# A change to a kernel

A Trainium2 kernel in Tile. Each change is traced through the code before it is run; then its result is given, and at the end why.

## The inputs

From the reference program:

~~~python
D_MODEL = 2048
BATCH = 1
SEQ = 256
DEPTH = 2
HEAD_DIM = 128
N_HEADS = D_MODEL // HEAD_DIM
MIX_WIDTH = N_HEADS * HEAD_DIM
A_HEADS = N_HEADS // 2
A_KV_HEADS = max(1, A_HEADS // 4)
A_GROUP = A_HEADS // A_KV_HEADS
A_Q = A_HEADS * HEAD_DIM
A_KV = A_KV_HEADS * HEAD_DIM
B_HEADS = N_HEADS - A_HEADS
B_QK_DIM = HEAD_DIM // 2
B_V_DIM = HEAD_DIM
B_QK2 = B_HEADS * 2 * B_QK_DIM
B_V = B_HEADS * B_V_DIM
GATE_EVEN = A_Q + B_V
IN_EVEN = A_Q + 2 * A_KV + 2 * B_QK2 + B_V + GATE_EVEN
C_HEADS = N_HEADS
C_WIDTH = C_HEADS * HEAD_DIM
C_PATTERNS = ((128, 1), (512, 4), (2048, 16))
IN_ODD = 4 * C_WIDTH
GRID_W = 64
ROPE_THETA = 10000.0
ROPE_PAIRS = HEAD_DIM // 4
Q_BLOCK = 128
NORM_EPS = 1e-6
SUBLN_EPS = 1e-5
NEG_INF = -1e30
kernel_name = 'hybrid_gqa_diff_dilated_encoder'
_drawn_inputs = setup_inputs
def setup_inputs(seed: int = 0) -> dict:
    key = jax.random.key(seed)
    ks = jax.random.split(key, 16)
    n_even = (DEPTH + 1) // 2
    n_odd = DEPTH // 2
    f32 = jnp.float32
    def gain(k, shape):
        return 1.0 + 0.02 * jax.random.normal(k, shape, f32)
    return {
        'x': jax.random.normal(ks[0], (BATCH, SEQ, D_MODEL), f32),
        'ln_even_g': gain(ks[1], (n_even, D_MODEL)),
        'w_in_even': jax.random.normal(ks[2], (n_even, D_MODEL, IN_EVEN), f32) * D_MODEL ** -0.5,
        'a_q_norm_g': gain(ks[3], (n_even, HEAD_DIM)),
        'a_k_norm_g': gain(ks[4], (n_even, HEAD_DIM)),
        'b_lambda_q1': 0.1 * jax.random.normal(ks[5], (n_even, B_QK_DIM), f32),
        'b_lambda_k1': 0.1 * jax.random.normal(ks[6], (n_even, B_QK_DIM), f32),
        'b_lambda_q2': 0.1 * jax.random.normal(ks[7], (n_even, B_QK_DIM), f32),
        'b_lambda_k2': 0.1 * jax.random.normal(ks[8], (n_even, B_QK_DIM), f32),
        'b_subln_g': gain(ks[9], (n_even, B_V_DIM)),
        'w_out_even': jax.random.normal(ks[10], (n_even, MIX_WIDTH, D_MODEL), f32) * MIX_WIDTH ** -0.5,
        'ln_odd_g': gain(ks[11], (n_odd, D_MODEL)),
        'w_in_odd': jax.random.normal(ks[12], (n_odd, D_MODEL, IN_ODD), f32) * D_MODEL ** -0.5,
        'w_out_odd': jax.random.normal(ks[13], (n_odd, C_WIDTH, D_MODEL), f32) * C_WIDTH ** -0.5,
        'final_norm_g': gain(ks[14], (D_MODEL,)),
    }
def setup_inputs(seed=0):
    import zlib
    import numpy as np
    out = dict(_drawn_inputs(seed))
    spreads = {}
    factors = {'ln_even_g': 4.059,
     'a_q_norm_g': 8.0,
     'a_k_norm_g': 8.0,
     'b_lambda_q1': 8.0,
     'b_lambda_q2': 2.794,
     'b_lambda_k2': 4.288,
     'b_subln_g': 7.581,
     'ln_odd_g': 8.0,
     'final_norm_g': 2.785}
    for name, (base, spread) in spreads.items():
        noise = np.random.default_rng([zlib.crc32(name.encode()), seed]).standard_normal(out[name].shape)
        drawn = base * np.exp(spread * noise) if base else spread * noise
        out[name] = __import__('jax').numpy.asarray(drawn.astype(out[name].dtype))
    for name, factor in factors.items():
        out[name] = (out[name] * factor).astype(out[name].dtype)
    return out
~~~

## The kernel

This version passes the check below.

~~~python
import math
from contextlib import ExitStack, nullcontext
import numpy as np
import concourse.bass as bass
import concourse.tile as tile
from concourse import mybir
from concourse.masks import make_identity
F32 = mybir.dt.float32
F32R = mybir.dt.float32r
AF = mybir.ActivationFunctionType
ALU = mybir.AluOpType
AX = mybir.AxisListType
PSUM = bass.MemoryType.PSUM
P = 128
D = 2048
S = 256
HD = 128
NK = D // P
NT = S // P
A_KV0 = 1024
B_Q0 = 1536
B_K0 = 2560
B_V0 = 3584
GATE_E = 4608
GRID_W = 64
ROPE_PAIRS = HD // 4
ROPE_THETA = 10000.0
C_PATTERNS = ((128, 1), (512, 4), (2048, 16))
NORM_EPS = 1e-6
SUBLN_EPS = 1e-5
NEG_INF = -1e30
WARM = 10
CHUNKS = ((0, 512), (512, 512), (1024, 512), (1536, 256), (1792, 256))
LAMBDA_INIT = 0.8 - 0.6 * math.exp(0.0)
def shape_constants():
    f = np.float32
    pos = np.arange(S)
    rows = (pos // GRID_W).astype(f)
    cols = (pos % GRID_W).astype(f)
    inv = (f(ROPE_THETA) ** (-np.arange(ROPE_PAIRS, dtype=f) / f(ROPE_PAIRS))).astype(f)
    ar, ac = rows[:, None] * inv[None], cols[:, None] * inv[None]
    cr, sr, cc, sc = np.cos(ar), np.sin(ar), np.cos(ac), np.sin(ac)
    ct = np.concatenate([cr, cr, cc, cc], 1).astype(f)
    st = np.concatenate([-sr, sr, -sc, sc], 1).astype(f)
    rope = np.stack([ct, st], 1).reshape(NT, P, 2, HD).transpose(1, 0, 2, 3)
    dist = np.abs(pos[:, None] - pos[None, :])
    count = np.zeros((S, S), np.int64)
    for window, dil in C_PATTERNS:
        half = window // (2 * dil)
        count += (dist % dil == 0) & (dist // dil <= half)
    mask = np.where(count > 0, np.log(np.maximum(count, 1)), NEG_INF).astype(f)
    geo = np.stack([dist.astype(f), mask], 0).reshape(2, NT, P, S).transpose(2, 0, 1, 3)
    return np.ascontiguousarray(rope), np.ascontiguousarray(geo)
def job_columns(name):
    if name == "even":
        cols = [(A_KV0, 512)]
        for g in range(4):
            c = g * 256
            cols += [(c, 256), (GATE_E + c, 256), (GATE_E + 1024 + c, 256), (B_Q0 + c, 256), (B_K0 + c, 256), (B_V0 + c, 256)]
        return cols
    if name == "odd":
        return [(i * D + g * 256, 256) for g in range(8) for i in (3, 0, 1, 2)]
    return list(CHUNKS)
def blocked(w, name):
    parts = []
    for c0, wd in job_columns(name):
        b = w[:, c0:c0 + wd].reshape(-1, 1024 // wd, P, wd).transpose(0, 2, 1, 3)
        parts.append(b.reshape(-1, P, 1024))
    return np.concatenate(parts, 0)
def block_index(name):
    where, n = {}, 0
    for c0, wd in job_columns(name):
        where[c0] = n
        n += D * wd // (P * 1024)
    return where
def trunk(ctx, tc, x, xt, w_even, w_oe, w_odd, w_oo, gain_cols, rows, final_g, rope_c, geo_c, out):
    nc = tc.nc
    x2 = x[0]
    out2 = out[0]
    w_even, w_oe, w_odd, w_oo = ((w, block_index(n)) for w, n in
                                 ((w_even, "even"), (w_oe, "out"), (w_odd, "odd"), (w_oo, "out")))
    const = ctx.enter_context(tc.tile_pool(name="const", bufs=1))
    keep = ctx.enter_context(tc.tile_pool(name="keep", bufs=1))
    wpool = ctx.enter_context(tc.tile_pool(name="wpool", bufs=3))
    acts = ctx.enter_context(tc.tile_pool(name="acts", bufs=16))
    heads = ctx.enter_context(tc.tile_pool(name="heads", bufs=2))
    work = ctx.enter_context(tc.tile_pool(name="work", bufs=2))
    small = ctx.enter_context(tc.tile_pool(name="small", bufs=4))
    acc = ctx.enter_context(tc.tile_pool(name="acc", bufs=4, space=PSUM))
    att = ctx.enter_context(tc.tile_pool(name="att", bufs=4, space=PSUM))
    V, A, G, T = nc.vector, nc.scalar, nc.gpsimd, nc.tensor
    def f(ap):
        return ap.bitcast(F32)
    tok = keep.tile([P, NT, D], F32, name="tok")
    gcol = const.tile([P, 2 * NK + 1], F32, name="gcol")
    A.dma_start(gcol, gain_cols)
    ones = const.tile([P, P], F32, name="ones")
    G.memset(ones, 1.0)
    ident = const.tile([P, P], F32, name="ident")
    make_identity(nc, ident)
    nhalf = const.tile([P, 8], F32, name="nhalf")
    G.memset(nhalf, -0.5)
    idle = att.tile([P, 512], F32, tag="att", name="idle")
    for _ in range(WARM):
        T.matmul(idle[:, :P], ones, ones, start=True, stop=True)
    loads, splits = [], []
    def wgroup(wb, c0, wd, kg, into=None, pieces=1):
        w, where = wb
        kn = 1024 // wd
        raw = wpool.tile([P, 1024], F32, tag="raw", name="raw")
        if into is None:
            hi = wpool.tile([P, kn, wd], F32R, tag="hi", name="hi")
            lo = wpool.tile([P, kn, wd], F32R, tag="lo", name="lo")
        else:
            hi, lo = into
        rv = raw.rearrange("p (k c) -> p k c", k=kn)
        n = kn // pieces
        for i in range(pieces):
            ks = slice(i * n, (i + 1) * n)
            cs = slice(i * n * wd, (i + 1) * n * wd)
            loads.append(nc.sync.dma_start(raw[:, cs], w[where[c0] + kg][:, cs]))
            with tc.high_priority():
                A.activation(hi[:, ks], rv[:, ks], AF.Copy)
                splits.append(V.tensor_sub(lo[:, ks], rv[:, ks], f(hi[:, ks])))
        return hi, lo
    def mm3(ps, ah, al, bh, bl, start, stop):
        T.matmul(ps, ah, bh, start=start, stop=False)
        T.matmul(ps, ah, bl, start=False, stop=False)
        T.matmul(ps, al, bh, start=False, stop=stop)
    def job_t(w, c0, wd, a, before=None):
        kn = 1024 // wd
        ps = [acc.tile([P, 512], F32, tag="acc", name=f"acc_t{t}")[:, :wd] for t in range(NT)]
        for kg in range(NK // kn):
            if before:
                before(kg)
            hi, lo = wgroup(w, c0, wd, kg, pieces=2 if before and kg == 0 and wd == 512 else 1)
            for t in range(NT):
                for kk in range(kn):
                    k = kg * kn + kk
                    ts = slice(t * P, (t + 1) * P)
                    mm3(ps[t], a[k][:, 0, ts], a[k][:, 1, ts], hi[:, kk], lo[:, kk], k == 0, k == NK - 1)
        return ps
    def job_e(w, c0, wd, a):
        kn = 1024 // wd
        ps = [acc.tile([P, 512], F32, tag="acc", name=f"acc_e{b}")[:, :S] for b in range(wd // P)]
        for kg in range(NK // kn):
            hi, lo = wgroup(w, c0, wd, kg)
            for b in range(wd // P):
                for kk in range(kn):
                    k = kg * kn + kk
                    bs = slice(b * P, (b + 1) * P)
                    mm3(ps[b], hi[:, kk, bs], lo[:, kk, bs], a[k][:, 0], a[k][:, 1], k == 0, k == NK - 1)
        return ps
    gsub = const.tile([P, 1], F32, name="gsub")
    V.tensor_scalar_mul(gsub, gcol[:, 2 * NK:2 * NK + 1], 1.0 - LAMBDA_INIT)
    UG = 4
    ug = [acts.tile([P, UG, 2, S], F32R, tag="u", name="u", bufs=NK // UG) for _ in range(NK // UG)]
    u = [ug[k // UG][:, k % UG] for k in range(NK)]
    def make_u(k, src, gain):
        A.activation(u[k][:, 0], src, AF.Copy, scale=gain)
        V.scalar_tensor_tensor(u[k][:, 1], src, gain, f(u[k][:, 0]), op0=ALU.mult, op1=ALU.subtract)
    def rsqrt_mean(ss, n, eps, width, tag="r"):
        r = small.tile([P, 8], F32, tag=tag, name=tag, bufs=2)[:, :width]
        V.tensor_scalar(r, ss, 1.0 / n, eps, op0=ALU.mult, op1=ALU.add)
        G.tensor_tensor(r, r, nhalf[:, :width], op=ALU.pow)
        return r
    def square_sum(part, src):
        sq = work.tile([P, 512], F32, tag="sq", name="sq", bufs=1)[:, :src.shape[-1]]
        A.activation(sq, src, AF.Square, accum_out=part)
    def token_stats(parts, scale):
        ss = small.tile([P, NT], F32, tag="ss", name="ss")
        V.reduce_sum(ss, parts, axis=AX.X)
        rstd = small.tile([P, NT], F32, tag="rstd", name="rstd", bufs=2)
        V.tensor_copy(rstd, rsqrt_mean(ss, D, NORM_EPS, NT))
        rs = small.tile([P, NT], F32, tag="rs", name="rs", bufs=2)
        V.tensor_scalar_mul(rs, rstd, scale)
        ps = att.tile([P, 512], F32, tag="att", name="bps")
        for t in range(NT):
            diag = work.tile([P, S], F32, tag="yf", name="diag")[:, :P]
            V.tensor_scalar_mul(diag, ident, rstd[:, t:t + 1])
            T.matmul(ps[:, t * P:(t + 1) * P], ones, diag, start=True, stop=True)
        bc = heads.tile([P, S], F32, tag="bc", name="bc", bufs=1)
        V.tensor_copy(bc, ps[:, :S])
        return rstd, rs, bc
    def split(hi, lo, src):
        A.activation(hi, src, AF.Copy)
        V.tensor_sub(lo, src, f(hi))
    def evac_q(ps, n=2):
        t = heads.tile([P, 2, 2, S], F32R, tag="q", name="q", bufs=2)
        for b in range(n):
            split(t[:, b, 0], t[:, b, 1], ps[b])
        return t
    def evac_k(ps, bc):
        t = heads.tile([P, 2, 2, S], F32R, tag="k", name="k", bufs=2)
        kf = work.tile([P, 2, S], F32, tag="kf", name="kf")
        for b in range(2):
            V.tensor_mul(kf[:, b], ps[b], bc)
        split(t[:, :, 0], t[:, :, 1], kf)
        return t
    def evac_q64(ps):
        t = heads.tile([P, 2, 2, S], F32R, tag="q", name="q", bufs=2)
        for b in range(2):
            for j in range(2):
                js, other = slice(64 * j, 64 * j + 64), slice(64 - 64 * j, 128 - 64 * j)
                A.activation(t[js, b, j], ps[b][js], AF.Copy)
                V.tensor_sub(t[other, b, j], ps[b][js], f(t[js, b, j]))
        return t
    def evac_k64(ps, bc):
        kh = heads.tile([P, 2, 2, S], F32R, tag="k", name="kh", bufs=2)
        kl = heads.tile([P, 2, 2, S], F32R, tag="k", name="kl", bufs=2)
        for j in range(2):
            js = slice(64 * j, 64 * j + 64)
            kd = work.tile([P, 2, S], F32, tag="kf", name="kd")
            for b in range(2):
                for i in range(2):
                    V.tensor_mul(kd[64 * i:64 * i + 64, b], ps[b][js], bc[js])
            split(kh[:, :, j], kl[:, :, j], kd)
        return kh, kl
    def evac_v(ps, rstd, c0=0, wd=256, tag="v"):
        v = heads.tile([P, NT, 2, 256], F32R, tag=tag, name=tag, bufs=1 if tag == "va" else 2)
        for t in range(NT):
            src = ps[t][:, c0:c0 + wd]
            A.activation(v[:, t, 0, :wd], src, AF.Copy, scale=rstd[:, t:t + 1])
            V.scalar_tensor_tensor(v[:, t, 1, :wd], src, rstd[:, t:t + 1], f(v[:, t, 0, :wd]), op0=ALU.mult, op1=ALU.subtract)
        return v
    def evac_gate(ps, bc):
        gt = heads.tile([P, 2, S], F32, tag="gate", name="gate", bufs=3)
        for b in range(2):
            V.tensor_mul(gt[:, b], ps[b], bc)
        e = work.tile([P, 2, S], F32, tag="e", name="e")
        A.activation(e, gt, AF.Exp, scale=-1.0)
        V.tensor_scalar_add(e, e, 1.0)
        for b in range(2):
            for c in range(0, S, S // 4):
                V.reciprocal(e[:, b, c:c + S // 4], e[:, b, c:c + S // 4])
        V.tensor_mul(gt, gt, e)
        return gt
    y = [None] * NK
    def bank():
        return att.tile([P, 512], F32, tag="att", name="bank")
    def scores(sp, qh, ql, kh, kl):
        for t in range(NT):
            ts = slice(t * P, (t + 1) * P)
            o = sp[:, t * S:(t + 1) * S]
            T.matmul(o, qh[:, ts], kh, start=t == 0, stop=False)
            T.matmul(o, qh[:, ts], kl, start=False, stop=False)
            T.matmul(o, ql[:, ts], kh, start=False, stop=t == NT - 1)
        return sp.rearrange("p (t k) -> p t k", t=NT)
    def softmax_parts(s, e):
        nm = small.tile([P, NT], F32, tag="nm", name="nm")
        V.tensor_reduce(nm, s, axis=AX.X, op=ALU.max, negate=True)
        den = small.tile([P, NT], F32, tag="den", name="den")
        for t in range(NT):
            A.activation(e[:, t], s[:, t], AF.Exp, bias=nm[:, t:t + 1], accum_out=den[:, t:t + 1])
        rden = small.tile([P, NT], F32, tag="rden", name="rden")
        V.reciprocal(rden, den)
        return rden
    def stile():
        return work.tile([P, 512], F32, tag="s", name="s", bufs=4).rearrange("p (t k) -> p t k", t=NT)
    def transposed(p, ps):
        for kt in range(NT):
            for t in range(NT):
                T.transpose(ps[:, kt * S + t * P:kt * S + (t + 1) * P], p[:, t, kt * P:(kt + 1) * P], ident)
        ph = heads.tile([P, NT, S], F32R, tag="ph", name="ph")
        pl = heads.tile([P, NT, S], F32R, tag="pl", name="pl")
        pv = ps.rearrange("p (t k) -> p t k", t=NT)
        split(ph, pl, pv)
        return ph, pl
    def finish_y(h, src, gate):
        yf = work.tile([P, S], F32, tag="yf", name="yf")
        V.tensor_mul(yf, src, gate)
        y[h] = acts.tile([P, 2, S], F32R, tag="y", name="y")
        split(y[h][:, 0], y[h][:, 1], yf)
    def weighted_v(h, p, v, vs, gate, ps):
        ph, pl = transposed(p, ps)
        o = ps[:, :S]
        for kt in range(NT):
            mm3(o, v[:, kt, 0, vs], v[:, kt, 1, vs], ph[:, kt], pl[:, kt], kt == 0, kt == NT - 1)
        finish_y(h, o, gate)
    def head_a(h, q, k, v, vs, gate):
        ps = bank()
        sp = scores(ps, q[:, 0], q[:, 1], k[:, 0], k[:, 1])
        p = stile()
        rden = softmax_parts(sp, p)
        for t in range(NT):
            V.tensor_scalar_mul(p[:, t], p[:, t], rden[:, t:t + 1])
        weighted_v(h, p, v, vs, gate, ps)
    def biased(sp, rs, bias):
        s = stile()
        for t in range(NT):
            V.scalar_tensor_tensor(s[:, t], sp[:, t], rs[:, t:t + 1], bias[:, t], op0=ALU.mult, op1=ALU.add)
        return s
    def alibi(slope, masked):
        b = work.tile([P, NT, S], F32, tag="bias", name="bias", bufs=2)
        G.tensor_scalar_mul(b, geo[:, 0], -slope)
        if masked:
            G.tensor_add(b, b, geo[:, 1])
        return b
    def head_b(h, i, q, kh, kl, v, vs, gate, rs):
        bias = alibi(2.0 ** -(i + 1), False)
        es, rd = [], []
        ps = [bank(), bank()]
        for j in range(2):
            for t in range(NT):
                o, qs = ps[j][:, t * S:(t + 1) * S], q[:, j, t * P:(t + 1) * P]
                T.matmul(o, qs, kh[:, j], start=t == 0, stop=False)
                T.matmul(o, qs, kl[:, j], start=False, stop=t == NT - 1)
            sp = ps[j].rearrange("p (t k) -> p t k", t=NT)
            s = biased(sp, rs, bias)
            rd.append(softmax_parts(s, s))
            es.append(s)
        V.tensor_scalar_mul(rd[1], rd[1], nlam[:, 0:1])
        p, e2 = es
        for t in range(NT):
            V.tensor_scalar_mul(p[:, t], p[:, t], rd[0][:, t:t + 1])
            V.scalar_tensor_tensor(p[:, t], e2[:, t], rd[1][:, t:t + 1], p[:, t], op0=ALU.mult, op1=ALU.add)
        ph, pl = transposed(p, ps[0])
        o = ps[1][:, :S]
        for kt in range(NT):
            mm3(o, v[:, kt, 0, vs], v[:, kt, 1, vs], ph[:, kt], pl[:, kt], kt == 0, kt == NT - 1)
        on = work.tile([P, S], F32, tag="on", name="on")
        A.copy(on, o)
        ss = small.tile([P, NT], F32, tag="ss", name="ss")
        ot, rb = ps[0][:, :S], ps[0][:, S:]
        for t in range(NT):
            ts = slice(t * P, (t + 1) * P)
            T.transpose(ot[:, ts], on[:, ts], ident)
            square_sum(ss[:, t:t + 1], ot[:, ts])
        r = rsqrt_mean(ss, HD, SUBLN_EPS, NT, "rb")
        for t in range(NT):
            T.transpose(rb[:, t * P:(t + 1) * P], r[:, t:t + 1].to_broadcast([P, P]), ident)
        V.scalar_tensor_tensor(on, on, gsub[:, 0:1], gate, op0=ALU.mult, op1=ALU.mult)
        finish_y(h, rb, on)
    def head_c(h, q, k, v, vs, gate, rs):
        bias = alibi(float(np.exp2(np.float32(-8.0 * (h + 1) / 16))), True)
        ps = bank()
        sp = scores(ps, q[:, 0], q[:, 1], k[:, 0], k[:, 1])
        p = biased(sp, rs, bias)
        rden = softmax_parts(p, p)
        for t in range(NT):
            V.tensor_scalar_mul(p[:, t], p[:, t], rden[:, t:t + 1])
        weighted_v(h, p, v, vs, gate, ps)
    parts = small.tile([P, NT, 4], F32, tag="parts", name="parts", bufs=1)
    def load_tok(i):
        t, cs = i // 2, slice(i % 2 * 1024, i % 2 * 1024 + 1024)
        with tc.issue_after(loads[-1].ins):
            nc.sync.dma_start(tok[:, t, cs], x2[t * P:(t + 1) * P, cs])
        for c in range(2):
            square_sum(parts[:, t, 2 * (i % 2) + c:2 * (i % 2) + c + 1], tok[:, t, cs.start + c * 512:cs.start + c * 512 + 512])
    def before(kg):
        xk = acts.tile([P, 2, S], F32, tag="y", name="xk")
        n = 1 if kg == 0 else 2
        for k in range(0, 2, n):
            with tc.issue_after(loads[-1].ins) if loads else nullcontext():
                nc.sync.dma_start(xk[:, k:k + n], xt[:, 2 * kg + k:2 * kg + k + n])
        for k in range(2):
            make_u(2 * kg + k, xk[:, k], gcol[:, 2 * kg + k:2 * kg + k + 1])
    ps_kv = job_t(w_even, A_KV0, 512, u, before)
    rope = work.tile([P, NT, 2, HD], F32, tag="e", name="rope")
    G.dma_start(rope, rope_c)
    geo = const.tile([P, 2, NT, S], F32, name="geo")
    G.dma_start(geo, geo_c)
    row = work.tile([P, 512], F32, tag="e", name="row")
    G.dma_start(row, rows.to_broadcast([P, 512]))
    hg = row[:, :256].rearrange("p (i e) -> p i e", i=2)
    lams = row[:, 256:].rearrange("p (i e) -> p i e", i=4)
    rq = const.tile([P, 2, NT, 2, HD], F32, name="rq")
    lp = small.tile([P, 2, 64], F32, tag="lp", name="lp", bufs=1)
    lsum = small.tile([P, 2], F32, tag="lsum", name="lsum", bufs=1)
    nlam = const.tile([P, 1], F32, name="nlam")
    with tc.issue_after(splits[-1].ins):
        for i in range(2):
            sc = 1.0 / math.sqrt(HD) if i == 0 else 1.0
            gs = hg[:, i].rearrange("p (s h e) -> p s h e", s=2, h=2)
            for t in range(NT):
                V.scalar_tensor_tensor(rq[:, i, t, 0], rope[:, t, 0], sc, hg[:, i], op0=ALU.mult, op1=ALU.mult)
                o4 = rq[:, i, t, 1].rearrange("p (s h e) -> p s h e", s=2, h=2)
                s4 = rope[:, t, 1].rearrange("p (s h e) -> p s h e", s=2, h=2)
                for hh in range(2):
                    V.scalar_tensor_tensor(o4[:, :, hh], s4[:, :, hh], sc, gs[:, :, 1 - hh], op0=ALU.mult, op1=ALU.mult)
            V.tensor_mul(lp[:, i], lams[:, 2 * i], lams[:, 2 * i + 1])
        V.reduce_sum(lsum, lp, axis=AX.X)
        A.activation(lsum, lsum, AF.Exp)
        V.tensor_scalar(nlam, lsum[:, 1:2], lsum[:, 0:1], -LAMBDA_INIT, op0=ALU.subtract, op1=ALU.add)
    def tok_heads(ps, i):
        z = work.tile([P, NT, 2 * HD], F32, tag="z", name="z")
        for t in range(NT):
            A.activation(z[:, t], ps[t][:, :2 * HD], AF.Copy, scale=rstd[:, t:t + 1])
        sq = work.tile([P, 512], F32, tag="sq", name="sq", bufs=1)
        A.activation(sq, z.rearrange("p t c -> p (t c)"), AF.Square)
        ss = small.tile([P, 4], F32, tag="ss4", name="ss4")
        V.reduce_sum(ss, sq.rearrange("p (n e) -> p n e", e=HD), axis=AX.X)
        r = rsqrt_mean(ss, HD, NORM_EPS, 4, "ra")
        z3 = z.rearrange("p t (n e) -> p (t n) e", n=2)
        V.tensor_mul(z3, z3, r.unsqueeze(2).to_broadcast([P, 4, HD]))
        t2 = work.tile([P, NT, 2 * HD], F32, tag="t2", name="t2", bufs=1)
        for t in range(NT):
            s5 = z[:, t].rearrange("p (n s h e) -> p n s h e", n=2, s=2, h=2)
            o5 = t2[:, t].rearrange("p (n s h e) -> p n s h e", n=2, s=2, h=2)
            tab = rq[:, i, t, 1].rearrange("p (s h e) -> p s h e", s=2, h=2)
            for hh in range(2):
                V.tensor_mul(o5[:, :, :, hh], s5[:, :, :, 1 - hh],
                             tab[:, :, hh].unsqueeze(1).to_broadcast([P, 2, 2, 32]))
        z4 = z.rearrange("p t (n e) -> p t n e", n=2)
        V.tensor_mul(z4, z4, rq[:, i, :, 0].unsqueeze(2).to_broadcast([P, NT, 2, HD]))
        V.tensor_add(z, z, t2)
        return z
    def pair_t(z, tag):
        ps = att.tile([P, 512], F32, tag="att", name="zt")
        for j in range(2):
            for t in range(NT):
                T.transpose(ps[:, j * S + t * P:j * S + (t + 1) * P], z[:, t, j * HD:(j + 1) * HD], ident)
        dst = heads.tile([P, 2, 2, S], F32R, tag=tag, name=tag, bufs=1 if tag == "ka" else 2)
        split(dst[:, :, 0], dst[:, :, 1], ps.rearrange("p (j k) -> p j k", j=2))
        return dst
    ps_q0 = job_t(w_even, 0, 256, u, load_tok)
    rstd, rs_b, bc = token_stats(parts, 1.0 / math.sqrt(64))
    v_a = evac_v(ps_kv, rstd, c0=256, tag="va")
    k_a = pair_t(tok_heads(ps_kv, 1), "ka")
    for g in range(4):
        half, c = g // 2, g * 256
        q = pair_t(tok_heads(job_t(w_even, c, 256, u) if g else ps_q0, 0), "q")
        gate = evac_gate(job_e(w_even, GATE_E + c, 256, u), bc)
        for j in range(2):
            head_a(2 * g + j, q[:, j], k_a[:, half], v_a, slice(half * HD, half * HD + HD), gate[:, j])
        gate = evac_gate(job_e(w_even, GATE_E + 1024 + c, 256, u), bc)
        q = evac_q64(job_e(w_even, B_Q0 + c, 256, u))
        kh, kl = evac_k64(job_e(w_even, B_K0 + c, 256, u), bc)
        v = evac_v(job_t(w_even, B_V0 + c, 256, u), rstd)
        for j in range(2):
            head_b(8 + 2 * g + j, 2 * g + j, q[:, j], kh[:, j], kl[:, j], v, slice(j * HD, j * HD + HD), gate[:, j], rs_b)
    y_even = list(y)
    un = [acts.tile([P, UG, 2, S], F32R, tag="u", name="u", bufs=NK // UG) for _ in range(NK // UG)]
    u = [un[k // UG][:, k % UG] for k in range(NK)]
    parts_o = small.tile([P, NT, 5], F32, tag="parts5", name="parts5", bufs=2)
    for i, (c0, wd) in enumerate(CHUNKS):
        ps = job_t(w_oe, c0, wd, y_even)
        cs = slice(c0, c0 + wd)
        for t in range(NT):
            V.tensor_add(tok[:, t, cs], tok[:, t, cs], ps[t])
        for k in range(c0 // P, (c0 + wd) // P):
            ps = att.tile([P, 512], F32, tag="att", name="xps")
            for t in range(NT):
                T.transpose(ps[:, t * P:(t + 1) * P], tok[:, t, k * P:(k + 1) * P], ident)
            make_u(k, ps[:, :S], gcol[:, NK + k:NK + k + 1])
        for t in range(NT):
            square_sum(parts_o[:, t, i:i + 1], tok[:, t, cs])
    stats = None
    for g in range(8):
        c = g * 256
        ps = job_e(w_odd, 3 * D + c, 256, u)
        if stats is None:
            stats = token_stats(parts_o, 1.0 / math.sqrt(HD))
        rstd, rs, bc = stats
        gate = evac_gate(ps, bc)
        q = evac_q(job_e(w_odd, c, 256, u))
        k = evac_k(job_e(w_odd, D + c, 256, u), bc)
        v = evac_v(job_t(w_odd, 2 * D + c, 256, u), rstd)
        for j in range(2):
            head_c(2 * g + j, q[:, j], k[:, j], v, slice(j * HD, j * HD + HD), gate[:, j], rs)
    parts = small.tile([P, NT, 5], F32, tag="parts5", name="parts5", bufs=2)
    gf = [work.tile([P, 512], F32, tag="s", name="gf", bufs=4) for _ in range(4)]
    for c in range(4):
        G.dma_start(gf[c], final_g[c * 512:(c + 1) * 512].unsqueeze(0).to_broadcast([P, 512]))
    def gfs(cs):
        return gf[cs.start // 512][:, cs.start % 512:cs.start % 512 + cs.stop - cs.start]
    def final_add(i, t, cs, ps, scaled=True):
        z = tok[:, t, cs]
        V.tensor_add(z, z, ps)
        square_sum(parts[:, t, i:i + 1], z)
        if scaled:
            V.tensor_mul(z, z, gfs(cs))
    for i, (c0, wd) in enumerate(CHUNKS[:4]):
        ps = job_t(w_oo, c0, wd, y)
        for t in range(NT):
            final_add(i, t, slice(c0, c0 + wd), ps[t])
    wl = [acts.tile([P, UG, 2, S], F32R, tag="u", name="u", bufs=NK // UG) for _ in range(NK // UG)]
    for kg in range(NK // UG):
        wgroup(w_oo, D - S, S, kg, into=(wl[kg][:, :, 0], wl[kg][:, :, 1]))
    for t in range(NT):
        ts = slice(t * P, (t + 1) * P)
        ps = acc.tile([P, 512], F32, tag="acc", name="acc_l")[:, :S]
        for k in range(NK):
            wk = wl[k // UG][:, k % UG]
            mm3(ps, y[k][:, 0, ts], y[k][:, 1, ts], wk[:, 0], wk[:, 1], k == 0, k == NK - 1)
        cs = slice(D - S, D)
        final_add(4, t, cs, ps, False)
        ms = small.tile([P, NT], F32, tag="ss", name="ms")[:, :1]
        V.reduce_sum(ms, parts[:, t, 0:4], axis=AX.X)
        V.tensor_scalar(ms, ms, 1.0 / D, NORM_EPS, op0=ALU.mult, op1=ALU.add)
        r = small.tile([P, 8], F32, tag="r", name="r", bufs=2)[:, :1]
        V.tensor_scalar(r, parts[:, t, 4:5], 1.0 / D, ms[:, 0:1], op0=ALU.mult, op1=ALU.add)
        G.tensor_tensor(r, r, nhalf[:, :1], op=ALU.pow)
        V.tensor_mul(tok[:, t, cs], tok[:, t, cs], gfs(cs))
        for c in range(4):
            z = tok[:, t, c * 512:(c + 1) * 512]
            if c == 1:
                A.activation(z, z, AF.Copy, scale=r[:, 0:1])
            else:
                V.tensor_scalar_mul(z, z, r[:, 0:1])
            nc.sync.dma_start(out2[ts, c * 512:(c + 1) * 512], z)
def kernel(**inputs):
    import concourse.bacc as bacc
    from concourse.bass_utils import run_bass_kernel_spmd
    nc = bacc.Bacc("TRN2", target_bir_lowering=False, num_devices=1)
    i = {n: np.asarray(a) for n, a in inputs.items()}
    rope, geo = shape_constants()
    given = [
        ("x", i["x"]),
        ("xt", i["x"][0].T.reshape(NK, P, S).transpose(1, 0, 2)),
        ("w_in_even", blocked(i["w_in_even"][0], "even")),
        ("w_out_even", blocked(i["w_out_even"][0], "out")),
        ("w_in_odd", blocked(i["w_in_odd"][0], "odd")),
        ("w_out_odd", blocked(i["w_out_odd"][0], "out")),
        ("gain_cols", np.concatenate([i[n].reshape(-1, P).T for n in ("ln_even_g", "ln_odd_g", "b_subln_g")], 1)),
        ("rows", np.concatenate([i[n] for n in ("a_q_norm_g", "a_k_norm_g", "b_lambda_q1", "b_lambda_k1",
                                                "b_lambda_q2", "b_lambda_k2")], 1)),
        ("final_norm_g", i["final_norm_g"]),
        ("rope", rope),
        ("geo", geo),
    ]
    arrays, args = {}, []
    for name, a in given:
        a = np.ascontiguousarray(a)
        arrays[f"in_{name}"] = a
        args.append(nc.dram_tensor(f"in_{name}", a.shape, mybir.dt.from_np(a.dtype), kind="ExternalInput").ap())
    out = nc.dram_tensor("out_0", (1, S, D), F32, kind="ExternalOutput").ap()
    with tile.TileContext(nc, schedule_with_timeline_sim=True) as tc, ExitStack() as ctx:
        trunk(ctx, tc, *args, out)
    r = run_bass_kernel_spmd(nc, [arrays], core_ids=[0])
    return r.results[0]["out_0"]
~~~

## The check

Each version is built for the chip and then run in the instruction-level simulator with its race detector on. The run must end, and the outputs must be finite and agree with the reference within bounds. A version can fail by a data race, a semaphore race, a deadlock, NaN or inf, wrong values, a read of memory that it has not written, or a refusal by the build. The simulator fills memory that was never written with NaN and refuses most reads of bytes that still belong to an earlier tile. Tile gives a tile its slot at its first write; tiles of one tag take their slots in the order in which the code first writes them, while other ready work may be reordered; a deadlock over slots is found when the kernel is built.

## Change 1, to the kernel above

~~~diff
--- before.py
+++ after.py
@@ -30,6 +30,7 @@
 SUBLN_EPS = 1e-5
 NEG_INF = -1e30
 WARM = 10
+SPLIT = 2
 CHUNKS = ((0, 512), (512, 512), (1024, 512), (1536, 256), (1792, 256))
 LAMBDA_INIT = 0.8 - 0.6 * math.exp(0.0)
 def shape_constants():
@@ -93,18 +94,19 @@
         return ap.bitcast(F32)
     tok = keep.tile([P, NT, D], F32, name="tok")
     gcol = const.tile([P, 2 * NK + 1], F32, name="gcol")
-    A.dma_start(gcol, gain_cols)
     ones = const.tile([P, P], F32, name="ones")
     G.memset(ones, 1.0)
     ident = const.tile([P, P], F32, name="ident")
     make_identity(nc, ident)
     nhalf = const.tile([P, 8], F32, name="nhalf")
     G.memset(nhalf, -0.5)
+    first = const.tile([P, 1], F32, name="first")
+    A.activation(first, ones[:, 0:1], AF.Exp)
     idle = att.tile([P, 512], F32, tag="att", name="idle")
     for _ in range(WARM):
         T.matmul(idle[:, :P], ones, ones, start=True, stop=True)
     loads, splits = [], []
-    def wgroup(wb, c0, wd, kg, into=None, pieces=1):
+    def wgroup(wb, c0, wd, kg, into=None, pieces=1, beside=None):
         w, where = wb
         kn = 1024 // wd
         raw = wpool.tile([P, 1024], F32, tag="raw", name="raw")
@@ -122,37 +124,48 @@
             with tc.high_priority():
                 A.activation(hi[:, ks], rv[:, ks], AF.Copy)
                 splits.append(V.tensor_sub(lo[:, ks], rv[:, ks], f(hi[:, ks])))
+            if beside:
+                beside(kg, i)
         return hi, lo
     def mm3(ps, ah, al, bh, bl, start, stop):
         T.matmul(ps, ah, bh, start=start, stop=False)
         T.matmul(ps, ah, bl, start=False, stop=False)
         T.matmul(ps, al, bh, start=False, stop=stop)
-    def job_t(w, c0, wd, a, before=None):
+    def job_t(w, c0, wd, a, beside=None, pieces=lambda kg: 1):
         kn = 1024 // wd
         ps = [acc.tile([P, 512], F32, tag="acc", name=f"acc_t{t}")[:, :wd] for t in range(NT)]
         for kg in range(NK // kn):
-            if before:
-                before(kg)
-            hi, lo = wgroup(w, c0, wd, kg, pieces=2 if before and kg == 0 and wd == 512 else 1)
+            hi, lo = wgroup(w, c0, wd, kg, pieces=pieces(kg), beside=beside)
             for t in range(NT):
                 for kk in range(kn):
                     k = kg * kn + kk
                     ts = slice(t * P, (t + 1) * P)
                     mm3(ps[t], a[k][:, 0, ts], a[k][:, 1, ts], hi[:, kk], lo[:, kk], k == 0, k == NK - 1)
         return ps
-    def job_e(w, c0, wd, a):
+    def job_e(w, c0, wd, a, wide=True):
         kn = 1024 // wd
-        ps = [acc.tile([P, 512], F32, tag="acc", name=f"acc_e{b}")[:, :S] for b in range(wd // P)]
+        ps = [acc.tile([P, 512], F32, tag="acc", name=f"acc_e{b}") for b in range(wd // P)]
         for kg in range(NK // kn):
             hi, lo = wgroup(w, c0, wd, kg)
             for b in range(wd // P):
                 for kk in range(kn):
                     k = kg * kn + kk
                     bs = slice(b * P, (b + 1) * P)
-                    mm3(ps[b], hi[:, kk, bs], lo[:, kk, bs], a[k][:, 0], a[k][:, 1], k == 0, k == NK - 1)
-        return ps
-    gsub = const.tile([P, 1], F32, name="gsub")
-    V.tensor_scalar_mul(gsub, gcol[:, 2 * NK:2 * NK + 1], 1.0 - LAMBDA_INIT)
+                    if wide:
+                        whole = (ps[b], hi[:, kk, bs], a[k].rearrange("p i s -> p (i s)"))
+                        half = (ps[b][:, :S], lo[:, kk, bs], a[k][:, 0])
+                        first, second = (whole, half) if k == 0 else (half, whole)
+                        T.matmul(*first, start=k == 0, stop=False)
+                        T.matmul(*second, start=False, stop=k == NK - 1)
+                    else:
+                        mm3(ps[b][:, :S], hi[:, kk, bs], lo[:, kk, bs], a[k][:, 0], a[k][:, 1], k == 0, k == NK - 1)
+        if not wide:
+            return [p[:, :S] for p in ps]
+        e = work.tile([P, 2, S], F32, tag="kf", name="sum")
+        for b in range(2):
+            A.activation(e[:, b], ps[b][:, S:], AF.Copy)
+            V.tensor_add(e[:, b], ps[b][:, :S], e[:, b])
+        return [e[:, b] for b in range(2)]
     UG = 4
     ug = [acts.tile([P, UG, 2, S], F32R, tag="u", name="u", bufs=NK // UG) for _ in range(NK // UG)]
     u = [ug[k // UG][:, k % UG] for k in range(NK)]
@@ -283,7 +296,7 @@
         p = stile()
         rden = softmax_parts(sp, p)
         for t in range(NT):
-            V.tensor_scalar_mul(p[:, t], p[:, t], rden[:, t:t + 1])
+            A.activation(p[:, t], p[:, t], AF.Copy, scale=rden[:, t:t + 1])
         weighted_v(h, p, v, vs, gate, ps)
     def biased(sp, rs, bias):
         s = stile()
@@ -312,7 +325,7 @@
         V.tensor_scalar_mul(rd[1], rd[1], nlam[:, 0:1])
         p, e2 = es
         for t in range(NT):
-            V.tensor_scalar_mul(p[:, t], p[:, t], rd[0][:, t:t + 1])
+            A.activation(p[:, t], p[:, t], AF.Copy, scale=rd[0][:, t:t + 1])
             V.scalar_tensor_tensor(p[:, t], e2[:, t], rd[1][:, t:t + 1], p[:, t], op0=ALU.mult, op1=ALU.add)
         ph, pl = transposed(p, ps[0])
         o = ps[1][:, :S]
@@ -338,32 +351,43 @@
         p = biased(sp, rs, bias)
         rden = softmax_parts(p, p)
         for t in range(NT):
-            V.tensor_scalar_mul(p[:, t], p[:, t], rden[:, t:t + 1])
+            A.activation(p[:, t], p[:, t], AF.Copy, scale=rden[:, t:t + 1])
         weighted_v(h, p, v, vs, gate, ps)
     parts = small.tile([P, NT, 4], F32, tag="parts", name="parts", bufs=1)
-    def load_tok(i):
+    def load_tok(i, _=0):
         t, cs = i // 2, slice(i % 2 * 1024, i % 2 * 1024 + 1024)
         with tc.issue_after(loads[-1].ins):
             nc.sync.dma_start(tok[:, t, cs], x2[t * P:(t + 1) * P, cs])
         for c in range(2):
             square_sum(parts[:, t, 2 * (i % 2) + c:2 * (i % 2) + c + 1], tok[:, t, cs.start + c * 512:cs.start + c * 512 + 512])
-    def before(kg):
-        xk = acts.tile([P, 2, S], F32, tag="y", name="xk")
-        n = 1 if kg == 0 else 2
-        for k in range(0, 2, n):
-            with tc.issue_after(loads[-1].ins) if loads else nullcontext():
-                nc.sync.dma_start(xk[:, k:k + n], xt[:, 2 * kg + k:2 * kg + k + n])
-        for k in range(2):
-            make_u(2 * kg + k, xk[:, k], gcol[:, 2 * kg + k:2 * kg + k + 1])
-    ps_kv = job_t(w_even, A_KV0, 512, u, before)
+    def load_xt(kg, i):
+        n = 2 // split_x(kg)
+        if i == 0:
+            xk[0] = acts.tile([P, 2, S], F32, tag="y", name="xk")
+        for k in range(i * n, i * n + n):
+            if k % n == 0:
+                with tc.issue_after(loads[-1].ins):
+                    nc.sync.dma_start(xk[0][:, k:k + n], xt[:, 2 * kg + k:2 * kg + k + n])
+                    if kg == 0 and k == 0:
+                        nc.sync.dma_start(gcol, gain_cols)
+            make_u(2 * kg + k, xk[0][:, k], gcol[:, 2 * kg + k:2 * kg + k + 1])
+        if i == 0 and 6 <= kg < 10:
+            load_tok(kg - 6)
+    xk = [None]
+    split_x = lambda kg: 2 if kg < SPLIT else 1
+    ps_kv = job_t(w_even, A_KV0, 512, u, load_xt, split_x)
+    gsub = const.tile([P, 1], F32, name="gsub")
+    V.tensor_scalar_mul(gsub, gcol[:, 2 * NK:2 * NK + 1], 1.0 - LAMBDA_INIT)
     rope = work.tile([P, NT, 2, HD], F32, tag="e", name="rope")
-    G.dma_start(rope, rope_c)
+    row = work.tile([P, 512], F32, tag="e", name="row")
     geo = const.tile([P, 2, NT, S], F32, name="geo")
-    G.dma_start(geo, geo_c)
-    row = work.tile([P, 512], F32, tag="e", name="row")
-    G.dma_start(row, rows.to_broadcast([P, 512]))
     hg = row[:, :256].rearrange("p (i e) -> p i e", i=2)
     lams = row[:, 256:].rearrange("p (i e) -> p i e", i=4)
+    ps_q0 = job_t(w_even, 0, 256, u, lambda kg, i: load_tok(kg + 2) if kg + 2 < 4 else None)
+    with tc.issue_after(loads[-1].ins):
+        nc.sync.dma_start(rope, rope_c)
+        nc.sync.dma_start(row, rows.to_broadcast([P, 512]))
+        nc.sync.dma_start(geo, geo_c)
     rq = const.tile([P, 2, NT, 2, HD], F32, name="rq")
     lp = small.tile([P, 2, 64], F32, tag="lp", name="lp", bufs=1)
     lsum = small.tile([P, 2], F32, tag="lsum", name="lsum", bufs=1)
@@ -413,19 +437,18 @@
         dst = heads.tile([P, 2, 2, S], F32R, tag=tag, name=tag, bufs=1 if tag == "ka" else 2)
         split(dst[:, :, 0], dst[:, :, 1], ps.rearrange("p (j k) -> p j k", j=2))
         return dst
-    ps_q0 = job_t(w_even, 0, 256, u, load_tok)
     rstd, rs_b, bc = token_stats(parts, 1.0 / math.sqrt(64))
     v_a = evac_v(ps_kv, rstd, c0=256, tag="va")
     k_a = pair_t(tok_heads(ps_kv, 1), "ka")
     for g in range(4):
         half, c = g // 2, g * 256
         q = pair_t(tok_heads(job_t(w_even, c, 256, u) if g else ps_q0, 0), "q")
-        gate = evac_gate(job_e(w_even, GATE_E + c, 256, u), bc)
+        gate = evac_gate(job_e(w_even, GATE_E + c, 256, u, False), bc)
         for j in range(2):
             head_a(2 * g + j, q[:, j], k_a[:, half], v_a, slice(half * HD, half * HD + HD), gate[:, j])
         gate = evac_gate(job_e(w_even, GATE_E + 1024 + c, 256, u), bc)
-        q = evac_q64(job_e(w_even, B_Q0 + c, 256, u))
-        kh, kl = evac_k64(job_e(w_even, B_K0 + c, 256, u), bc)
+        q = evac_q64(job_e(w_even, B_Q0 + c, 256, u, False))
+        kh, kl = evac_k64(job_e(w_even, B_K0 + c, 256, u, False), bc)
         v = evac_v(job_t(w_even, B_V0 + c, 256, u), rstd)
         for j in range(2):
             head_b(8 + 2 * g + j, 2 * g + j, q[:, j], kh[:, j], kl[:, j], v, slice(j * HD, j * HD + HD), gate[:, j], rs_b)
@@ -492,13 +515,13 @@
         V.tensor_scalar(r, parts[:, t, 4:5], 1.0 / D, ms[:, 0:1], op0=ALU.mult, op1=ALU.add)
         G.tensor_tensor(r, r, nhalf[:, :1], op=ALU.pow)
         V.tensor_mul(tok[:, t, cs], tok[:, t, cs], gfs(cs))
-        for c in range(4):
-            z = tok[:, t, c * 512:(c + 1) * 512]
-            if c == 1:
+        for c0, c1, eng in ((0, 256, V), (256, 768, A), (768, 1280, V), (1280, D, V)):
+            z = tok[:, t, c0:c1]
+            if eng is A:
                 A.activation(z, z, AF.Copy, scale=r[:, 0:1])
             else:
                 V.tensor_scalar_mul(z, z, r[:, 0:1])
-            nc.sync.dma_start(out2[ts, c * 512:(c + 1) * 512], z)
+            nc.sync.dma_start(out2[ts, c0:c1], z)
 def kernel(**inputs):
     import concourse.bacc as bacc
     from concourse.bass_utils import run_bass_kernel_spmd
~~~

### Trace

1. Inventory, in diff order.
- `SPLIT = 2` is added. The `gcol` DMA leaves the ACT queue. New const tile `first` [128,1] is written by an Exp.
- `wgroup` gains `beside(kg, i)`, called once per piece. `job_t` takes `beside` and a `pieces` function.
- `job_e` gains `wide`: full-bank acc tiles, 512-column matmuls, then a sum into a work tile of tag "kf". `gsub` moves below `ps_kv`.
- The probability scaling in heads a, b and c moves from `V` to `A`.
- `load_xt` replaces `before`. `load_tok` calls are split over two jobs. `rope`, `row` and `geo` load on sync after `ps_q0`.
- `wide=False` is passed for the even A gate, B q and B k.
- The final output is cut at 256, 768 and 1280.

2. `first`. `A.activation(first, ones[:, 0:1], AF.Exp)` reads ones that `G.memset(ones, 1.0)` wrote, and nobody reads the result. exp(1) is finite. Inside `job_e`, does `first, second = ...` clobber this tile? The assignment makes `first` local to `job_e`, and every use there follows it.

3. Space per partition, in bytes.
- tok is 16384. wpool is 3·3·4096 = 36864. acts is 4·8192 + 16·2048 = 65536.
- heads: q 8192, k 8192, va 4096, v 8192, gate 6144, bc 1024, ph and pl 8192, ka 4096, giving 48128.
- work: sq 2048, yf 2048, kf 4096, e 4096, s 8192, bias 4096, on 2048, z 4096, t2 2048, giving 32768. "sum" has kf's size and tag and adds nothing.
- const with 32-byte rounding: 160+512+512+32+32+4096+4096+32 = 9472, plus 32 for `first`. small comes to about 1664.
- The total is 210848, against about 208 KiB. About 2 KiB is left. PSUM stays at 4+4 banks.

4. The first job, wd=512, so kn=2 and kg runs 0..7.
- kg=0: `pieces(0)` is 2, so n = 1 in `wgroup`. The raw load is appended to `loads` before `beside`, so `loads[-1]` exists. In `load_xt`, n = 2//2 = 1. At i=0 a new xk is taken, k=0 loads `xk[0][:, 0:1]` and `gcol`, then `make_u(0, ...)`. At i=1, k=1 loads `xk[0][:, 1:2]`, then `make_u(1, ...)`.
- kg=1 is the same, for u 2 and 3.
- kg=2: one piece, n=2, k in 0..1. Only k=0 satisfies `k % n == 0` and it loads both; then come `make_u(4)` and `make_u(5)`.
- kg=7 gives u 14 and 15. All sixteen are written before the matmuls of their kg, because `wgroup` returns first.
- Is gcol read before its write? The first reader in program order is `make_u(0)`, after the DMA line. `gsub` comes after the job and is first used in `head_b`. Both reads are of bytes already written under that name.

5. tok coverage. The condition `6 <= kg < 10` meets kg 6 and 7 only, so `load_tok(0)` and `load_tok(1)` run. Is half of tok missing? In `ps_q0` wd=256 gives kg 0..3, and `kg + 2 < 4` admits kg 0 and 1, which call `load_tok(2)` and `load_tok(3)`. Indices 0..3 fill both t and both 1024-column halves, and all eight columns of `parts` before `token_stats`.

6. Waiting cycles at the start. The xt DMA is now behind the raw load of its own piece. The raw load of kg=3 needs the raw slot of kg=0, freed by the splits of kg=0. The hi slot for kg=3 needs the matmuls of kg=0, which need u 0 and 1, whose xt DMA follows only load 0. Every edge points backwards. Tag "y" has 16 slots for eight xk.

7. Tables. rope and row are the first two tiles of tag "e", with two slots, and both are written by sync DMAs in that order. `evac_gate` takes its "e" later, after the rq and lambda instructions release them. `issue_after(splits[-1].ins)` now names the last split of `ps_q0`, which depends on weights and matmuls and not on rq. acc holds kv's 2 tiles and q0's 2, as many as its slots, and neither job needs a third. `rq` is read first in `tok_heads`, after the block. The broadcast is on the source side (rows is [1,512]) with no cast, which the HWDGE path may carry.

8. Wide accumulation. `a[k]` is [128,2,256], contiguous, so "p (i s)" is 512 columns, exactly 2 KiB of one bank.
- k=0: `whole` has start=True and writes hi·uh in 0..255 and hi·ul in 256..511. Then `half` adds lo·uh in 0..255.
- k=7: `half` adds first, then `whole`, both without start.
- k=15: `half`, then `whole` with stop=True, which closes both halves.
Does `half` ever clear the bank's bits? The Trainium skill's PSUM page says a start clears the bits of the entire bank in the quadrants written; the only start is the first matmul in the bank, and it covers all columns. Each b has its own bank. The terms are the same three as in `mm3`.

9. The sum. `A.activation(e[:, b], ps[b][:, S:], AF.Copy)`, then `V.tensor_add(e[:, b], ps[b][:, :S], e[:, b])`. The add has one PSUM input, within that page's limit of one for VectorE. Could ACT and DVE collide in the bank? The add reads what ACT wrote into `e[:, b]`, so it waits for that read to finish; b=0 and b=1 are different banks, and the last matmul is a producer of both.

10. Users of the sum. `evac_gate` and `evac_q` read it from SBUF, all from partition 0. `evac_k` holds the sum while it fills `kf`: two tiles in two slots. The next "kf" needs the k sum, freed by the multiplies into `kf`. In the odd layer the first sum is written before `token_stats`, and nothing in stats needs a "kf" slot. `evac_k64` and `evac_q64` take partition halves and receive PSUM slices through `wide=False`, so their operands keep their form.

11. Scaling on `A`: a [128,1] scale pointer, in place with identical input and output, SBUF. In `head_b` the following `V.scalar_tensor_tensor` reads and writes `p[:, t]`, a tracked dependency. Values are unchanged.

12. The output. Widths 256+512+512+768 = 2048, no gap or overlap. Columns 0..1791 are scaled by gf in `final_add`, and 1792..2047 by the `gfs(cs)` multiply before the loop. `eng is A` compares the same local object. Each store follows its scaling on the same `z`.

13. Weighing. No certain fault was found, and no possible one stayed open. The riskiest new access is the 512-column accumulation read by two engines; it closes with `start=k == 0` on `whole` alone and with the add's dependence on `e[:, b]`. The remaining risk is in the schedule around the moved DMAs, where every dependency followed points backwards. The forecast is a pass.

Verdict before the run: it passes the check (chance of passing: 90 in 100).

### Result

The version passed the check.

## Why change 1 passed

A near version read memory that it had not written, or went out of bounds:

~~~text
RuntimeError: Attempt to read data for sbuf tensor rope_326 (id: 54) accessed memory that's uninitialized
~~~

From that version to this one:

~~~diff
--- before.py
+++ after.py
@@ -384,4 +384,9 @@
     hg = row[:, :256].rearrange("p (i e) -> p i e", i=2)
     lams = row[:, 256:].rearrange("p (i e) -> p i e", i=4)
+    ps_q0 = job_t(w_even, 0, 256, u, lambda kg, i: load_tok(kg + 2) if kg + 2 < 4 else None)
+    with tc.issue_after(loads[-1].ins):
+        nc.sync.dma_start(rope, rope_c)
+        nc.sync.dma_start(row, rows.to_broadcast([P, 512]))
+        nc.sync.dma_start(geo, geo_c)
     rq = const.tile([P, 2, NT, 2, HD], F32, name="rq")
     lp = small.tile([P, 2, 64], F32, tag="lp", name="lp", bufs=1)
@@ -433,9 +438,4 @@
         split(dst[:, :, 0], dst[:, :, 1], ps.rearrange("p (j k) -> p j k", j=2))
         return dst
-    ps_q0 = job_t(w_even, 0, 256, u, lambda kg, i: load_tok(kg + 2) if kg + 2 < 4 else None)
-    with tc.issue_after(loads[-1].ins):
-        nc.sync.dma_start(rope, rope_c)
-        nc.sync.dma_start(row, rows.to_broadcast([P, 512]))
-        nc.sync.dma_start(geo, geo_c)
     rstd, rs_b, bc = token_stats(parts, 1.0 / math.sqrt(64))
     v_a = evac_v(ps_kv, rstd, c0=256, tag="va")
~~~

The place that could most easily break is the moved table load. The first reader of `rope` is `V.scalar_tensor_tensor(rq[:, i, t, 0], rope[:, t, 0], sc, hg[:, i], ...)`, in the block under `tc.issue_after(splits[-1].ins)`. In this version `nc.sync.dma_start(rope, rope_c)` and the `row` load stand before that block in program order, so each read has an earlier write to wait for. `geo` is also loaded before `alibi` first reads it.

In the near version the same three DMAs stood after `pair_t`, below the `rq` block. The readers were traced first, so no write to `rope` preceded them. The message "sbuf tensor rope_326 ... uninitialized" names that tile. It does not name the instruction; the `rq` line is likely, since it and its sibling on `rope[:, t, 1]` are the only readers. The rule comes from the code and the message: a tile's write must be traced before its read, and `issue_after` orders only behind the named instruction.

The other new risk, the 512-column accumulation, holds because the only start, `start=k == 0` on `whole`, covers the whole bank before `half` adds to it.

The trace in hindsight. Step 8 decided the main numerical risk, and steps 4 and 5 correctly closed the moved `gcol` read and the coverage of `tok`. The space terms recount to 210848 bytes, about 2 KiB below the limit of about 208 KiB.

Step 7 is thin at the place where the near version failed. It gives the order of the two DMAs on tag "e" and says `rq` is read after its block, but never states that the `rope` and `row` loads precede the reads inside that block. The named riskiest access was the wide accumulation instead. The result settles the slot doubts of steps 6, 7 and 10 for the build and the simulator; a chip was not run.

To carry over. When a change moves the DMA that fills a table past other code, list every reader of that tile and check that the load stands before the first one in program order; an `issue_after` edge does not supply a missing write.
